# A change to a kernel

A Trainium2 kernel in Tile. Each change is traced through the code before it is run; then its result is given, and at the end why.

## The reference

~~~python
import math
import jax, jax.numpy as jnp
from jax import lax
import numpy as np
D_MODEL = 1024
BATCH = 1
SEQ = 512
DEPTH = 1
D_RNN = D_MODEL // 2
N_RNN_BLOCKS = 8
RNN_BLOCK = D_RNN // N_RNN_BLOCKS
CONV_WIDTH = 4
CONV_LEFT = 2
LRU_C = 8.0
N_ATTN_HEADS = 8
HEAD_DIM = 64
D_ATTN = N_ATTN_HEADS * HEAD_DIM
DILATED_PATTERNS = ((128, 1), (512, 4), (2048, 16))
Q_BLOCK = 128
N_BUCKETS = 32
MAX_DISTANCE = 1024
D_MIX = D_RNN + D_ATTN
D_IN = 2 * D_RNN + 3 * D_ATTN
D_FF = 4 * D_MODEL
EPS = 1e-6
NEG_INF = -1e30
kernel_name = "hybrid_rglru_dilated_attn_block"
def rms_norm(x, g):
    xf = x.astype(jnp.float32)
    y = xf * lax.rsqrt(jnp.mean(xf * xf, axis=-1, keepdims=True) + EPS)
    return (y * g.astype(jnp.float32)).astype(x.dtype)
def t5_bucket(rel):
    nb = N_BUCKETS // 2
    max_exact = nb // 2
    ret = jnp.where(rel > 0, nb, 0)
    n = jnp.abs(rel)
    nf = jnp.maximum(n, 1).astype(jnp.float32)
    large = max_exact + (jnp.log(nf / max_exact) / math.log(MAX_DISTANCE / max_exact)
                         * (nb - max_exact)).astype(jnp.int32)
    large = jnp.minimum(large, nb - 1)
    return ret + jnp.where(n < max_exact, n, large)
def centred_depthwise_conv(x, w, b):
    S = x.shape[1]
    xp = jnp.pad(x, ((0, 0), (CONV_LEFT, CONV_WIDTH - 1 - CONV_LEFT), (0, 0)))
    y = b
    for k in range(CONV_WIDTH):
        y = y + xp[:, k:k + S] * w[k]
    return y
def rg_lru(x, wa, ba, wx, bx, lam, reverse):
    B, S, _ = x.shape
    xb = x.reshape(B, S, N_RNN_BLOCKS, RNN_BLOCK)
    r = jax.nn.sigmoid((jnp.einsum('bsnc,ncd->bsnd', xb, wa).reshape(B, S, D_RNN) + ba).astype(jnp.float32))
    i = jax.nn.sigmoid((jnp.einsum('bsnc,ncd->bsnd', xb, wx).reshape(B, S, D_RNN) + bx).astype(jnp.float32))
    log_a = -LRU_C * jax.nn.softplus(-lam.astype(jnp.float32)) * r
    a = jnp.exp(log_a)
    b_in = jnp.sqrt(-jnp.expm1(2.0 * log_a)) * (i * x.astype(jnp.float32))
    def combine(c1, c2):
        a1, b1 = c1
        a2, b2 = c2
        return a1 * a2, a2 * b1 + b2
    _, h = lax.associative_scan(combine, (a, b_in), reverse=reverse, axis=1)
    return h
def dilated_attention(q, k, v, rel_bias):
    B, S, H, Dh = q.shape
    nb = S // Q_BLOCK
    scale = Dh ** -0.5
    pats = []
    for window, dil in DILATED_PATTERNS:
        half = window // (2 * dil)
        offs = jnp.arange(-half, half + 1, dtype=jnp.int32) * dil
        bias = rel_bias[t5_bucket(offs)].astype(jnp.float32).T
        pats.append((offs, bias))
    q_blocks = q.reshape(B, nb, Q_BLOCK, H, Dh).transpose(1, 0, 2, 3, 4)
    def one_block(args):
        qb, n = args
        pos = n * Q_BLOCK + jnp.arange(Q_BLOCK, dtype=jnp.int32)
        outs, lses = [], []
        for offs, bias in pats:
            kpos = pos[:, None] + offs[None, :]
            valid = (kpos >= 0) & (kpos < S)
            kidx = jnp.clip(kpos, 0, S - 1)
            kg = k[:, kidx]
            vg = v[:, kidx]
            logits = jnp.einsum('bqhd,bqjhd->bhqj', qb, kg).astype(jnp.float32) * scale
            logits = logits + bias[None, :, None, :]
            logits = jnp.where(valid[None, None], logits, NEG_INF)
            lse = jax.nn.logsumexp(logits, axis=-1)
            p = jnp.exp(logits - lse[..., None])
            outs.append(jnp.einsum('bhqj,bqjhd->bqhd', p.astype(v.dtype), vg).astype(jnp.float32))
            lses.append(lse)
        w = jax.nn.softmax(jnp.stack(lses, axis=0), axis=0)
        w = jnp.transpose(w, (0, 1, 3, 2))[..., None]
        o = jnp.sum(w * jnp.stack(outs, axis=0), axis=0)
        return o.astype(q.dtype)
    out = lax.map(one_block, (q_blocks, jnp.arange(nb, dtype=jnp.int32)))
    return out.transpose(1, 0, 2, 3, 4).reshape(B, S, H * Dh)
def setup_inputs(seed: int = 0) -> dict:
    key = jax.random.key(seed)
    ks = jax.random.split(key, 24)
    f32 = jnp.float32
    def nrm(k, shape, s):
        return jax.random.normal(k, shape, f32) * s
    def gain(k, shape):
        return 1.0 + 0.02 * jax.random.normal(k, shape, f32)
    def lam(k):
        u = jax.random.uniform(k, (DEPTH, D_RNN), f32, minval=0.9, maxval=0.999)
        s = u ** (1.0 / LRU_C)
        return jnp.log(s) - jnp.log1p(-s)
    return {
        "x": jax.random.normal(ks[0], (BATCH, SEQ, D_MODEL), f32),
        "attn_norm_g": gain(ks[1], (DEPTH, D_MODEL)),
        "w_in": nrm(ks[2], (DEPTH, D_MODEL, D_IN), D_MODEL ** -0.5),
        "conv_w": nrm(ks[3], (DEPTH, CONV_WIDTH, D_RNN), CONV_WIDTH ** -0.5),
        "conv_b": nrm(ks[4], (DEPTH, D_RNN), 0.01),
        "lru_wa_fwd": nrm(ks[5], (DEPTH, N_RNN_BLOCKS, RNN_BLOCK, RNN_BLOCK), RNN_BLOCK ** -0.5),
        "lru_ba_fwd": nrm(ks[6], (DEPTH, D_RNN), 0.01),
        "lru_wx_fwd": nrm(ks[7], (DEPTH, N_RNN_BLOCKS, RNN_BLOCK, RNN_BLOCK), RNN_BLOCK ** -0.5),
        "lru_bx_fwd": nrm(ks[8], (DEPTH, D_RNN), 0.01),
        "lru_lam_fwd": lam(ks[9]),
        "lru_wa_bwd": nrm(ks[10], (DEPTH, N_RNN_BLOCKS, RNN_BLOCK, RNN_BLOCK), RNN_BLOCK ** -0.5),
        "lru_ba_bwd": nrm(ks[11], (DEPTH, D_RNN), 0.01),
        "lru_wx_bwd": nrm(ks[12], (DEPTH, N_RNN_BLOCKS, RNN_BLOCK, RNN_BLOCK), RNN_BLOCK ** -0.5),
        "lru_bx_bwd": nrm(ks[13], (DEPTH, D_RNN), 0.01),
        "lru_lam_bwd": lam(ks[14]),
        "rel_bias": nrm(ks[15], (N_BUCKETS, N_ATTN_HEADS), 0.5),
        "norm_rnn_g": gain(ks[16], (DEPTH, D_RNN)),
        "norm_attn_g": gain(ks[17], (DEPTH, D_ATTN)),
        "w_out": nrm(ks[18], (DEPTH, D_MIX, D_MODEL), D_MIX ** -0.5),
        "mlp_norm_g": gain(ks[19], (DEPTH, D_MODEL)),
        "w_up": nrm(ks[20], (DEPTH, D_MODEL, D_FF), D_MODEL ** -0.5),
        "w_down": nrm(ks[21], (DEPTH, D_FF, D_MODEL), D_FF ** -0.5),
        "final_norm_g": gain(ks[22], (D_MODEL,)),
    }
def reference(x, attn_norm_g, w_in, conv_w, conv_b,
              lru_wa_fwd, lru_ba_fwd, lru_wx_fwd, lru_bx_fwd, lru_lam_fwd,
              lru_wa_bwd, lru_ba_bwd, lru_wx_bwd, lru_bx_bwd, lru_lam_bwd,
              rel_bias, norm_rnn_g, norm_attn_g, w_out,
              mlp_norm_g, w_up, w_down, final_norm_g):
    B, S, _ = x.shape
    for l in range(DEPTH):
        h = rms_norm(x, attn_norm_g[l])
        proj = h @ w_in[l]
        xr, gate, q, k, v = jnp.split(
            proj, [D_RNN, 2 * D_RNN, 2 * D_RNN + D_ATTN, 2 * D_RNN + 2 * D_ATTN], axis=-1)
        xr = centred_depthwise_conv(xr, conv_w[l], conv_b[l])
        h_f = rg_lru(xr, lru_wa_fwd[l], lru_ba_fwd[l], lru_wx_fwd[l], lru_bx_fwd[l], lru_lam_fwd[l], False)
        h_b = rg_lru(xr, lru_wa_bwd[l], lru_ba_bwd[l], lru_wx_bwd[l], lru_bx_bwd[l], lru_lam_bwd[l], True)
        y_rnn = (h_f + h_b).astype(x.dtype) * jax.nn.gelu(gate)
        qh = q.reshape(B, S, N_ATTN_HEADS, HEAD_DIM)
        kh = k.reshape(B, S, N_ATTN_HEADS, HEAD_DIM)
        vh = v.reshape(B, S, N_ATTN_HEADS, HEAD_DIM)
        y_attn = dilated_attention(qh, kh, vh, rel_bias)
        mix = jnp.concatenate([rms_norm(y_rnn, norm_rnn_g[l]), rms_norm(y_attn, norm_attn_g[l])], axis=-1)
        x = x + mix @ w_out[l]
        h = rms_norm(x, mlp_norm_g[l])
        x = x + jnp.square(jax.nn.relu(h @ w_up[l])) @ w_down[l]
    return rms_norm(x, final_norm_g)
_drawn_inputs = setup_inputs
def setup_inputs(seed=0):
    import zlib
    import numpy as np
    out = dict(_drawn_inputs(seed))
    spreads = {}
    factors = {'lru_ba_fwd': 41.056,
     'lru_bx_fwd': 31.713,
     'lru_ba_bwd': 41.651,
     'lru_bx_bwd': 30.773,
     'norm_rnn_g': 74.933,
     'norm_attn_g': 79.315,
     'mlp_norm_g': 14.172,
     'final_norm_g': 22.615}
    for name, (base, spread) in spreads.items():
        noise = np.random.default_rng([zlib.crc32(name.encode()), seed]).standard_normal(out[name].shape)
        drawn = base * np.exp(spread * noise) if base else spread * noise
        out[name] = __import__('jax').numpy.asarray(drawn.astype(out[name].dtype))
    for name, factor in factors.items():
        out[name] = (out[name] * factor).astype(out[name].dtype)
    return out
~~~

## The kernel

This version passes the check below.

~~~python
import math
from collections import deque
from contextlib import ExitStack
import numpy as np
import concourse.bass as bass
import concourse.tile as tile
from concourse import mybir
from concourse._compat import with_exitstack
from concourse.masks import make_identity
FT = mybir.dt.float32
FR = mybir.dt.float32r
AF = mybir.ActivationFunctionType
OP = mybir.AluOpType
P = 128
S = 512
D = 1024
KD = D // P
NH = 8
DH = 64
NBUCK = 32
MAXD = 1024
PATTERNS = ((128, 1), (512, 4), (2048, 16))
EPS = 1e-6
LRU_C = 8.0
NEG = -1e30
DFF = 4096
NF = DFF // P
PRE = 4
GA = 3
SC_V = (20, 22, 24, 26, 28, 30)
SC_G = (0, 2, 8, 10, 16, 18, 24, 26)
HF = NF // 2
VEC = {}
_o = 0
for _n, _w in (("ag", 8), ("w0", 4), ("w1", 4), ("w2", 4), ("w3", 4), ("cb", 4),
               ("ba0", 4), ("bx0", 4), ("ba1", 4), ("bx1", 4), ("lam", 8),
               ("yg", 8), ("mg", 8)):
    VEC[_n] = _o
    _o += _w
NVEC = _o
def bias_onehot():
    rel = np.arange(-(S - 1), S)
    m = np.zeros(rel.shape, np.int64)
    for window, dil in PATTERNS:
        half = window // (2 * dil)
        m += (rel % dil == 0) & (np.abs(rel) <= half * dil)
    nb = NBUCK // 2
    me = nb // 2
    n = np.abs(rel)
    nf = np.maximum(n, 1).astype(np.float32)
    large = me + (np.log(nf / np.float32(me)) / np.float32(math.log(MAXD / me))
                  * np.float32(nb - me)).astype(np.int32)
    large = np.minimum(large, nb - 1)
    bucket = np.where(rel > 0, nb, 0) + np.where(n < me, n, large)
    oh = np.zeros((NBUCK + 1, 2 * S), np.float32)
    oh[NBUCK, :] = NEG
    idx = np.arange(rel.size)
    keep = m > 0
    oh[bucket[keep], idx[keep]] = 1.0
    oh[NBUCK, idx[keep]] = np.log(m[keep].astype(np.float64)).astype(np.float32)
    return oh
@with_exitstack
def hybrid_kernel(ctx: ExitStack, tc, xw, xT, w_in, w_v, w_out, w_up, w_dn, gates, vecs, rel, onehot, fg, out):
    nc = tc.nc
    consts = ctx.enter_context(tc.tile_pool(name="consts", bufs=1))
    big = ctx.enter_context(tc.tile_pool(name="big", bufs=1))
    stream = ctx.enter_context(tc.tile_pool(name="stream", bufs=3))
    work = ctx.enter_context(tc.tile_pool(name="work", bufs=1))
    dram = ctx.enter_context(tc.tile_pool(name="dram", bufs=1, space=bass.MemoryType.DRAM))
    psum = ctx.enter_context(tc.tile_pool(name="psum", bufs=1, space=bass.MemoryType.PSUM))
    ctx.enter_context(tc.manual_schedule(engines={nc.tensor.engine, nc.scalar.engine, nc.vector.engine, nc.gpsimd.engine}))
    act = nc.scalar.activation
    stt = nc.vector.scalar_tensor_tensor
    NG = 49
    def g_(name, dt=FT, shape=(P, S)):
        return work.tile(list(shape), dt, name=name, tag="g", bufs=NG)
    def small(name, w):
        return work.tile([P, w], FT, name=name, tag="sm%d" % w, bufs=8)
    def ps_(name, tag):
        return psum.tile([P, S], FT, name=name, tag=tag, bufs={"pj": 4, "gs": 2, "et": 2}[tag])
    def f(t):
        return t.bitcast(FT)
    vt = consts.tile([P, NVEC], FT, name="vt")
    nc.scalar.dma_start(vt, vecs)
    def vec(n, i):
        return vt[:, VEC[n] + i:VEC[n] + i + 1]
    ones = consts.tile([P, P], FT, name="ones")
    nc.vector.memset(ones, 1.0)
    epsb = consts.tile([P, 1], FT, name="epsb")
    nc.vector.memset(epsb, EPS)
    ident = consts.tile([P, P], FT, name="ident")
    make_identity(nc, ident)
    mhalf = consts.tile([P, 4], FT, name="mhalf")
    nc.gpsimd.memset(mhalf, -0.5)
    warm = consts.tile([P, 1], FT, name="warm")
    act(warm, epsb, AF.Exp)
    pwarm = ps_("pwarm", "et")
    for _ in range(6):
        nc.tensor.matmul(pwarm[:, :P], lhsT=ones, rhs=ones, start=True, stop=True)
    def softplus_consts():
        ts, tt = nc.gpsimd.tensor_scalar, nc.gpsimd.tensor_tensor
        lam = vt[:, VEC["lam"]:VEC["lam"] + 8]
        e8, sp, z, z2, pl = [small(n, 8) for n in ("e8", "sp8", "z8", "z28", "pl8")]
        cneg = consts.tile([P, 8], FT, name="cneg")
        chalf = consts.tile([P, 8], FT, name="chalf")
        stt(e8, lam, -1.0, lam, op0=OP.mult, op1=OP.max)
        nc.vector.tensor_scalar(sp, lam, -1.0, 0.0, op0=OP.mult, op1=OP.max)
        yield
        act(e8, e8, AF.Exp, scale=-1.0)
        yield
        nc.vector.tensor_scalar(z, e8, 2.0, None, op0=OP.add)
        nc.vector.reciprocal(z, z)
        tt(z, z, e8, op=OP.mult)
        tt(z2, z, z, op=OP.mult)
        ts(pl, z2, 1.0 / 19, 1.0 / 17, op0=OP.mult, op1=OP.add)
        for c in (15, 13, 11, 9, 7, 5, 3, 1):
            if c == 7:
                yield
            tt(pl, pl, z2, op=OP.mult)
            ts(pl, pl, 1.0 / c, None, op0=OP.add)
        tt(pl, pl, z, op=OP.mult)
        ts(pl, pl, 2.0, None, op0=OP.mult)
        tt(sp, pl, sp, op=OP.add)
        ts(cneg, sp, -LRU_C, None, op0=OP.mult)
        ts(chalf, sp, 0.5 * LRU_C, None, op0=OP.mult)
        yield cneg, chalf
    spc = softplus_consts()
    next(spc)
    chunks = []
    chunks.extend([None] * 3)
    chunks.append(w_in[3])
    for kp in range(4):
        chunks.append(w_v[kp])
    for ct in range(4, 8):
        chunks.append(w_in[ct])
    for p in range(4):
        chunks.append(w_in[8 + p])
        chunks.append(w_in[12 + p])
    for h in range(2):
        for c in range(4):
            chunks.append(w_out[h, c])
    for h in range(2):
        for ff in range(HF):
            chunks.append(w_up[h * HF + ff])
        for n in range(2):
            for kk in range(HF // 2):
                chunks.append(w_dn[h, n, kk])
    C_V, C_G, C_QK, C_WO, C_UP = 4, 8, 12, 20, 28
    raws, splits = {}, {}
    st = {"rc": 0}
    def emit_dma(i):
        if i < len(chunks):
            r = stream.tile([P, 1024], FT, name="wraw", tag="wraw", bufs=3)
            nc.sync.dma_start(r, chunks[i])
            raws[i] = r
    def conv_hi(i):
        if i < len(chunks):
            hi = stream.tile([P, 1024], FR, name="whi", tag="whi", bufs=4)
            act(hi, raws[i], AF.Copy)
            splits[i] = (hi,)
    def conv_lo(i):
        if i < len(chunks):
            r = raws.pop(i)
            lo = stream.tile([P, 1024], FR, name="wlo", tag="wlo", bufs=4)
            nc.vector.tensor_tensor(lo, r, f(splits[i][0]), op=OP.subtract)
            splits[i] += (lo,)
        emit_dma(i + 3)
    def feed(c, k):
        if k == 2:
            conv_hi(c + 3)
        elif k == 4:
            conv_lo(c + 3)
    def mm3(o, a, b, first, last):
        nc.tensor.matmul(o, lhsT=a[0], rhs=b[0], start=first, stop=False)
        nc.tensor.matmul(o, lhsT=a[0], rhs=b[1], start=False, stop=False)
        nc.tensor.matmul(o, lhsT=a[1], rhs=b[0], start=False, stop=last)
    gwr = {}
    def gate_load(t):
        gwr[t] = g_("gwr")
        nc.sync.dma_start(gwr[t], gates[t])
    h_hi = big.tile([P, KD, S], FR, name="h_hi", tag="bigA")
    h_lo = big.tile([P, KD, S], FR, name="h_lo", tag="bigB")
    XW = S + 3 * P
    xwt, w3 = [], []
    for k in range(KD):
        if 4 <= k < 7:
            xwt.append(stream.tile([P, 1024], FT, name="wraw", tag="wraw", bufs=3)[:, :XW])
        else:
            xwt.append(work.tile([P, XW], FT, name="tw", tag="tw", bufs=4))
        if k == 0:
            nc.sync.dma_start(xwt[0][:, :S], xw[0][:, :S])
            nc.sync.dma_start(xwt[0][:, S:], xw[0][:, S:])
        else:
            nc.sync.dma_start(xwt[k], xw[k])
    sqx = {}
    def cvx(k):
        x, w = xwt[k][:, :S], xwt[k][:, S:]
        act(h_hi[:, k, :], x, AF.Copy, scale=vec("ag", k))
        hi, lo = g_("w3h", FR), g_("w3l", FR)
        act(hi[:, :3 * P], w, AF.Copy)
        stt(h_lo[:, k, :], x, vec("ag", k), f(h_hi)[:, k, :], op0=OP.mult, op1=OP.subtract)
        nc.vector.tensor_tensor(lo[:, :3 * P], w, f(hi)[:, :3 * P], op=OP.subtract)
        w3.append((hi, lo))
    def sq(k):
        sqx[k] = g_("sqx")
        act(sqx[k], xwt[k][:, :S], AF.Square)
    def addsq(k):
        nc.vector.tensor_tensor(sqx[0], sqx[0], sqx.pop(k), op=OP.add)
    cvx(0)
    next(spc)
    sq(0)
    next(spc)
    for k in range(1, KD):
        cvx(k)
        sq(k)
        if k >= 2:
            addsq(k - 1)
    emit_dma(3)
    for t in range(4):
        gate_load(t)
    emit_dma(4)
    addsq(7)
    emit_dma(5)
    def hk(k):
        return (h_hi[:, k, :], h_lo[:, k, :])
    def wk(c, k):
        if c < 3:
            return tuple(t[:, c * P:(c + 1) * P] for t in w3[k])
        hi, lo = splits[c]
        return (hi[:, k * P:(k + 1) * P], lo[:, k * P:(k + 1) * P])
    pxr = {t: ps_("pxr", "pj") for t in range(3)}
    for k in range(KD):
        for t in range(3):
            mm3(pxr[t], wk(t, k), hk(k), k == 0, k == KD - 1)
    def fan(t, c, n, w):
        base = t[:, c:c + 1]
        return bass.AP(tensor=base.tensor, offset=base.offset, ap=[base.ap[0]] + ([[1, n]] if n > 1 else []) + [[0, w]])
    def rows_of(cols, tag):
        pr = ps_("prow", tag)
        for tt in range(4):
            nc.tensor.transpose(pr[:, tt * P:(tt + 1) * P], cols(tt), ident)
        return pr
    def rstd_cols(ssc, n):
        v = small("rv", 4)
        nc.vector.tensor_scalar(v, ssc, 1.0 / n, EPS, op0=OP.mult, op1=OP.add)
        r = consts.tile([P, 4], FT, name="rcol_%d" % st["rc"])
        st["rc"] += 1
        nc.gpsimd.tensor_tensor(r, v, mhalf, op=OP.pow)
        return r
    def row_tile(cols, tag):
        pr = rows_of(lambda tt: fan(cols, tt, 1, P), tag)
        r = g_("rrow")
        act(r, pr, AF.Copy)
        return r
    def col_sums(ss, tag):
        pc = ps_("pcs", tag)
        for tt in range(4):
            nc.tensor.matmul(pc[:, tt:tt + 1], lhsT=ss[:, tt * P:(tt + 1) * P], rhs=ones[:, 0:1], start=True, stop=True)
        return pc[:, 0:4]
    ssx = sqx[0]
    relt = consts.tile([NBUCK + 1, NH], FT, name="relt")
    nc.scalar.dma_start(relt, rel)
    oht = [work.tile([NBUCK + 1, S], FT, name="oht", tag="g", bufs=NG) for _ in range(2)]
    for i in range(2):
        nc.scalar.dma_start(oht[i], onehot[:, i * S:(i + 1) * S])
    nbd = dram.tile([NH, 2 * S], FT, name="nbd")
    def bias_prep():
        for i in range(2):
            pbz = ps_("pbias", "pj")
            nc.tensor.matmul(pbz[0:NH, :], lhsT=relt, rhs=oht[i], start=True, stop=True)
            nbs = g_("nbs", shape=(NH, S))
            nc.vector.tensor_scalar(nbs, pbz[0:NH, :], -1.0, None, op0=OP.mult)
            nc.scalar.dma_start(nbd[:, i * S:(i + 1) * S], nbs)
    tws = {}
    def load_tw(h):
        t = work.tile([P, 896], FT, name="tw", tag="tw", bufs=4)
        ap = bass.AP(tensor=nbd.tensor, offset=nbd.offset + h * 2 * S, ap=[[1, P], [1, 896]])
        nc.sync.dma_start(t, ap)
        tws[h] = t
    xc, xch, xcl, gt = {}, {}, {}, {}
    gwt, gact = {}, {}
    def gate_weights(t):
        raw = gwr.pop(t)
        hi, lo = g_("gwh", FR), g_("gwl", FR)
        act(hi, raw, AF.Copy)
        nc.gpsimd.tensor_tensor(lo, raw, f(hi), op=OP.subtract)
        gwt[t] = (hi, lo)
    xrt = {}
    def conv_a(t, pp):
        xr = g_("xr")
        nc.vector.tensor_tensor(xr, pp, rstd, op=OP.mult)
        c = g_("xc")
        act(c, xr, AF.Identity, scale=vec("w2", t), bias=vec("cb", t))
        xrt[t], xc[t] = xr, c
    def conv_b(t):
        xr, c = xrt.pop(t), xc[t]
        stt(c[:, 2:], xr[:, :S - 2], vec("w0", t), c[:, 2:], op0=OP.mult, op1=OP.add)
        stt(c[:, 1:], xr[:, :S - 1], vec("w1", t), c[:, 1:], op0=OP.mult, op1=OP.add)
        stt(c[:, :S - 1], xr[:, 1:], vec("w3", t), c[:, :S - 1], op0=OP.mult, op1=OP.add)
    def conv_h(t):
        xch[t] = g_("xch", FR)
        act(xch[t], xc[t], AF.Copy)
    def conv_c(t):
        xcl[t] = g_("xcl", FR)
        nc.vector.tensor_tensor(xcl[t], xc[t], f(xch[t]), op=OP.subtract)
    def lru_gate(t, m):
        hi, lo = gwt[t]
        pg = ps_("pg", "pj")
        sl = slice(m * P, (m + 1) * P)
        mm3(pg, (hi[:, sl], lo[:, sl]), (xch[t], xcl[t]), True, True)
        o = g_("ga")
        act(o, pg, AF.Sigmoid, bias=vec(("ba0", "bx0", "ba1", "bx1")[m], t))
        gact[t, m] = o
    def lru_x(t):
        for m in (1, 3):
            o = gact[t, m]
            nc.vector.tensor_tensor(o, o, xc[t], op=OP.mult)
        del gwt[t], xc[t], xch[t], xcl[t]
    lru_a, lru_t = {}, {}
    def lru_exp(t):
        for d in range(2):
            r = gact[t, 2 * d]
            a = g_("la")
            act(a, r, AF.Exp, scale=cneg[:, d * 4 + t:d * 4 + t + 1])
            act(r, r, AF.Tanh, scale=chalf[:, d * 4 + t:d * 4 + t + 1])
            lru_a[t, d] = a
    def lru_sqrt(t):
        for d in range(2):
            act(gact[t, 2 * d], gact[t, 2 * d], AF.Sqrt)
    def lru_gelu(t):
        act(gt[t], gt[t], AF.Gelu_apprx_tanh)
    def scan_ops(t):
        hs = []
        def one(d):
            def pre():
                r, ix, a = gact[t, 2 * d], gact.pop((t, 2 * d + 1)), lru_a[t, d]
                stt(r, a, 1.0, r, op0=OP.add, op1=OP.mult)
                nc.vector.tensor_tensor(ix, ix, r, op=OP.mult)
                hs.append(ix)
            def run():
                r, ix, a = gact.pop((t, 2 * d)), hs.pop(), lru_a.pop((t, d))
                if d == 0:
                    nc.vector.tensor_tensor_scan(r, a, ix, 0.0, op0=OP.mult, op1=OP.add)
                else:
                    nc.vector.tensor_tensor_scan(r[:, ::-1], a[:, ::-1], ix[:, ::-1], 0.0, op0=OP.mult, op1=OP.add)
                hs.append(r)
            return [pre, run]
        ops = one(0)
        p1, r1 = one(1)
        def pre1():
            keep = hs.pop()
            p1()
            hs.append(keep)
            hs[0], hs[1] = hs[1], hs[0]
        def keep_hs():
            r1()
            scanned[t] = hs
        return ops + [pre1, keep_hs]
    scanned = {}
    def scan_ops_end(t):
        def both():
            hs, g = scanned.pop(t), gt.pop(t)
            nc.vector.tensor_tensor(hs[0], hs[0], hs[1], op=OP.add)
            nc.vector.tensor_tensor(g, g, hs[0], op=OP.mult)
            yrnn[t] = g
        return both
    ycat = {}
    ssy = {}
    pend = {}
    def y_sq(y, half):
        pend[half] = g_("ysq")
        act(pend[half], y, AF.Square)
    def y_add(half):
        q = pend.pop(half)
        if half in ssy:
            nc.vector.tensor_tensor(ssy[half], ssy[half], q, op=OP.add)
        else:
            ssy[half] = q
    def y_hi(k, y):
        ycat[k] = (g_("yh", FR), g_("yl", FR))
        act(ycat[k][0], y, AF.Copy, scale=vec("yg", k))
    def y_lo(k, y):
        hi, lo = ycat[k]
        stt(lo, y, vec("yg", k), f(hi), op0=OP.mult, op1=OP.subtract)
    yrnn = {}
    rr = {}
    rc = {}
    def rnn_cols():
        rc[0] = rstd_cols(col_sums(ssy[0], "et"), S)
    def rnn_rows():
        rr[0] = row_tile(rc[0], "et")
    def rnn_scaled(*ts):
        for t in ts:
            nc.vector.tensor_tensor(yrnn[t], yrnn[t], rr[0], op=OP.mult)
    def rnn_split(*ts):
        for t in ts:
            y_hi(t, yrnn[t])
        for t in ts:
            y_lo(t, yrnn.pop(t))
    def proj_thunks(c, tag, done):
        o = {}
        def mk(k):
            def run():
                if k == 0:
                    o["p"] = ps_("pp", tag)
                mm3(o["p"], wk(c, k), hk(k), k == 0, k == KD - 1)
                feed(c, k)
                if k == KD - 1:
                    done(o["p"])
            return run
        return [mk(k) for k in range(KD)]
    def gate_evac(t, p):
        g = g_("gt")
        nc.vector.tensor_tensor(g, p, rstd, op=OP.mult)
        gt[t] = g
    def weave(main, sub, first, step):
        for n, th in enumerate(main):
            th()
            if sub and n >= first and (n - first) % step == 0:
                sub.popleft()()
    pxr[3] = ps_("pxr", "pj")
    def xmm(ks):
        for k in ks:
            mm3(pxr[3], wk(3, k), hk(k), k == 0, k == KD - 1)
    conv_hi(3)
    conv_lo(3)
    gate_weights(0)
    rcol = rstd_cols(col_sums(ssx, "et"), D)
    conv_hi(4)
    gate_weights(1)
    cneg, chalf = next(spc)
    xmm((0, 1))
    xmm((2,))
    conv_lo(4)
    rstd = row_tile(rcol, "et")
    conv_a(0, pxr[0])
    conv_a(1, pxr[1])
    gate_weights(2)
    xmm((3, 4))
    conv_b(0)
    conv_h(0)
    conv_a(2, pxr[2])
    gate_weights(3)
    conv_hi(5)
    xmm((5, 6))
    conv_b(1)
    conv_h(1)
    conv_c(0)
    xmm((7,))
    conv_a(3, pxr[3])
    conv_c(1)
    pv = {}
    vtag = {0: "et", 2: "gs", 3: "gs", 1: "et"}
    steps = [(k, tt) for k in range(KD) for tt in (0, 2, 3, 1)]
    for n, (k, tt) in enumerate(steps):
        c = C_V + k // 2
        if k == 0:
            pv[tt] = ps_("pv", vtag[tt])
        hi, lo = splits[c]
        sl = slice((k % 2) * S, (k % 2 + 1) * S)
        tsl = slice(tt * P, (tt + 1) * P)
        mm3(pv[tt], (h_hi[:, k, tsl], h_lo[:, k, tsl]), (hi[:, sl], lo[:, sl]), k == 0, k == KD - 1)
        if n >= 16:
            feed(c, n % 8)
        if n in (8, 11, 14):
            conv_hi({8: 6, 11: 7, 14: 8}[n])
        if n in (9, 12, 15):
            conv_lo({9: 6, 12: 7, 15: 8}[n])
        if n >= GA and n < GA + 12 and (n - GA) % 3:
            t, m = (n - GA) // 3, 2 * ((n - GA) % 3 - 1)
            lru_gate(t, m)
            lru_gate(t, m + 1)
        if n == 0:
            conv_lo(5)
            conv_b(2)
        if n == 2:
            conv_b(3)
        if n == GA + 1:
            conv_h(2)
            conv_c(2)
        if n == GA + 2:
            conv_h(3)
            conv_c(3)
        if n - GA in (11, 12, 14, 15):
            lru_x({11: 0, 12: 1, 14: 2, 15: 3}[n - GA])
        if n - GA in (12, 13, 20, 22):
            lru_exp({12: 0, 13: 1, 20: 2, 22: 3}[n - GA])
        if n - GA in (16, 17, 27, 28):
            lru_sqrt({16: 0, 17: 1, 27: 2, 28: 3}[n - GA])
        if n == 18:
            bias_prep()
            load_tw(0)
            load_tw(1)
        if n == 19:
            scans = deque()
            for t in range(4):
                scans.extend(scan_ops(t)[:4])
        if n in SC_V:
            scans.popleft()()
    vs = big.tile([P, 4, S], FT, name="vs", tag="bigC")
    last = [scan_ops_end(t) for t in range(4)]
    def gate_done(t):
        def run(p):
            gate_evac(t, p)
        return run
    gsteps = [th for t in range(4) for th in proj_thunks(C_G + t, "pj", gate_done(t))]
    for n, th in enumerate(gsteps):
        th()
        if n in SC_G:
            scans.popleft()()
        if n in (7, 9, 15, 17):
            tt = {7: 0, 9: 2, 15: 3, 17: 1}[n]
            act(vs[:, tt, :], pv[tt], AF.Copy, scale=rcol[:, tt:tt + 1])
        if n >= 8 and n % 8 == 3:
            lru_gelu(n // 8 - 1)
    qs, ks = {}, {}
    def q_evac(p, pp):
        t = g_("qraw")
        stt(t[:, ::-1], pp, -(DH ** -0.5), rstd, op0=OP.mult, op1=OP.mult)
        qs[p] = t
    def k_evac(p, pp):
        t = g_("kraw")
        nc.vector.tensor_tensor(t, pp, rstd, op=OP.mult)
        ks[p] = t
    et, en, zs = {}, {}, {}
    psq = {}
    def att_s(p, qt):
        c0 = P * qt
        psq[p] = [ps_("ps", "gs") for _ in range(2)]
        for e in range(2):
            r = slice(64 * e, 64 * e + 64)
            nc.tensor.matmul(psq[p][e], lhsT=qs[p][r, c0:c0 + P], rhs=ks[p][r, :], start=True, stop=True)
    def att_e(p, qt):
        if qt == 0:
            en[2 * p], en[2 * p + 1] = [], []
            zs[p] = small("zz", 8)
        pss = psq.pop(p)
        c0 = P * qt
        for e in range(2):
            h = 2 * p + e
            t = g_("e")
            mn = small("mn", 1)
            nc.vector.tensor_tensor_reduce(t, pss[e], tws[h][:, c0:c0 + S], 1.0, 3.0e38, OP.add, OP.min, mn)
            act(t, t, AF.Exp, scale=-1.0, bias=mn, accum_out=zs[p][:, 2 * qt + e:2 * qt + e + 1])
            en[h].append(t)
        if qt == 3:
            del qs[p], ks[p], tws[2 * p], tws[2 * p + 1]
    def att_t(h, jt):
        pt = ps_("pt", "et")
        for qt in range(4):
            nc.tensor.transpose(pt[:, qt * P:(qt + 1) * P], en[h][qt][:, jt * P:(jt + 1) * P], ident)
        t = g_("ett")
        act(t, pt, AF.Copy)
        et[h, jt] = t
        if jt == 3:
            del en[h]
    pav, zrow, rzbs = {}, {}, {}
    def att_z(p):
        rz = small("rz", 8)
        nc.vector.reciprocal(rz, zs.pop(p))
        rzb = g_("rzb")
        nc.vector.tensor_copy(rzb, fan(rz, 0, 8, DH))
        rzbs[p] = rzb
    def att_r(p):
        rzb = rzbs.pop(p)
        pr = rows_of(lambda tt: rzb[:, tt * P:(tt + 1) * P], "et")
        zrow[p] = g_("zrow")
        act(zrow[p], pr, AF.Copy)
    def att_av(p, jts):
        if 0 in jts:
            pav[p] = ps_("pav", "pj")
        for jt in jts:
            for e in range(2):
                a = slice(64 * e, 64 * e + 64)
                h = 2 * p + e
                nc.tensor.matmul(pav[p][a, :], lhsT=vs[:, jt, h * DH:(h + 1) * DH], rhs=et.pop((h, jt)),
                                 start=jt == 0, stop=jt == 3)
        if 3 in jts:
            y = g_("yp")
            nc.vector.tensor_tensor(y[:, ::-1], pav.pop(p), zrow.pop(p), op=OP.mult)
            y_sq(y, 1)
            y_hi(4 + p, y)
            y_lo(4 + p, y)
            y_add(1)
    def q_thunks(p, is_k, tag="pj"):
        c = C_QK + 2 * p + is_k
        o = {}
        def mk(k):
            def run():
                if k == 0:
                    o["p"] = ps_("pqk", tag)
                mm3(o["p"], wk(c, k), hk(k), k == 0, k == KD - 1)
                feed(c, k)
                if k == KD - 1:
                    (k_evac if is_k else q_evac)(p, o["p"])
            return run
        return [mk(k) for k in range(KD)]
    x1 = {}
    def wok(c, j, k):
        hi, lo = splits[c]
        sl = slice((j * 4 + k) * P, (j * 4 + k + 1) * P)
        return hi[:, sl], lo[:, sl]
    def wo_thunks(half, c2):
        c = C_WO + half * 4 + c2
        o = {}
        def mk(j, k):
            def run():
                if k == 0:
                    o["p"] = ps_("pwo", "pj")
                mm3(o["p"], wok(c, j, k), ycat[half * 4 + k], k == 0, k == 3)
                feed(c, 4 * j + k)
                if k == 3:
                    cc = 2 * c2 + j
                    nc.vector.tensor_tensor(x1[cc], x1[cc], o["p"], op=OP.add)
            return run
        return [mk(j, k) for j in range(2) for k in range(4)]
    for n, th in enumerate(q_thunks(0, 0) + q_thunks(0, 1)):
        th()
        if n == 3:
            lru_gelu(3)
        if scans and n in (1, 5):
            scans.popleft()()
    fillers = deque()
    def fill(n):
        for _ in range(n):
            if fillers and fillers[0] is None:
                fillers.popleft()
                load_x()
            if fillers:
                fillers.popleft()()
    for p in range(1, 4):
        fillers.extend(q_thunks(p, 0) + q_thunks(p, 1))
    fillers.append(None)
    for c2 in range(4):
        fillers.extend(wo_thunks(0, c2))
    def load_x():
        xb = big.tile([P, KD, S], FT, name="x1", tag="bigA")
        for cc in range(KD):
            x1[cc] = xb[:, cc, :]
            nc.sync.dma_start(x1[cc], xT[cc])
    def rnn_end(t):
        last[t]()
    def rnn_sq(t):
        y_sq(yrnn[t], 0)
    fill(PRE)
    assert not scans
    early = {(0, 2): [lambda: rnn_sq(0)],
             (0, 3): [lambda: y_add(0), lambda: rnn_sq(1)],
             (1, 0): [lambda: y_add(0), lambda: rnn_sq(2)],
             (1, 1): [lambda: y_add(0), lambda: rnn_sq(3)],
             (1, 2): [lambda: y_add(0)]}
    late = {(0, 0): [lambda: rnn_end(0)], (0, 1): [lambda: rnn_end(1)],
            (0, 2): [lambda: rnn_end(2)], (0, 3): [lambda: rnn_end(3)],
            (1, 2): [rnn_cols], (1, 3): [rnn_rows, lambda: rnn_scaled(0, 1)],
            (2, 0): [lambda: rnn_split(0, 1), lambda: rnn_scaled(2, 3)],
            (2, 1): [lambda: rnn_split(2, 3)]}
    for i in range(5):
        for u in range(4):
            if i < 4:
                att_s(i, u)
                if u == 0 and i < 3:
                    load_tw(2 * i + 2)
                if u == 2 and i < 3:
                    load_tw(2 * i + 3)
            if i >= 1:
                att_t(2 * i - 2, u)
                att_t(2 * i - 1, u)
            if i < 4:
                att_e(i, u)
            if u == 2 and i >= 1:
                att_av(i - 1, (0, 1))
            if u == 0 and i >= 2:
                att_av(i - 2, (2, 3))
            if u == 0 and i >= 1:
                att_z(i - 1)
            for e in early.pop((i, u), ()):
                e()
            fill(2)
            if u == 1 and i >= 1:
                att_r(i - 1)
            fill(2)
            for e in late.pop((i, u), ()):
                e()
    fill(8)
    assert not fillers and not scans
    h2h = big.tile([P, KD, S], FR, name="h2h", tag="bigB")
    h2l = big.tile([P, KD, S], FR, name="h2l", tag="bigC")
    pw = {}
    tags = ["gs", "gs", "pj", "pj", "pj", "pj", "et", "et"]
    def wo_b(cc, k):
        c = C_WO + 4 + cc // 2
        if k == 0:
            pw[cc] = ps_("pwo", tags[cc])
        mm3(pw[cc], wok(c, cc % 2, k), ycat[4 + k], k == 0, k == 3)
    def wo_x(cc):
        t = g_("wot")
        nc.vector.tensor_tensor(t, pw[cc], rr[1], op=OP.mult)
        nc.vector.tensor_tensor(x1[cc], x1[cc], t, op=OP.add)
        act(h2h[:, cc, :], x1[cc], AF.Copy, scale=vec("mg", cc))
    def wo_l(cc):
        stt(h2l[:, cc, :], x1[cc], vec("mg", cc), f(h2h)[:, cc, :], op0=OP.mult, op1=OP.subtract)
    c = C_WO + 4
    wo_b(0, 0)
    wo_b(0, 1)
    conv_hi(c + 3)
    att_av(3, (2, 3))
    wo_b(0, 2)
    for k in range(3):
        wo_b(1, k)
    wo_b(2, 0)
    conv_lo(c + 3)
    cs = col_sums(ssy[1], "et")
    rc1 = rstd_cols(cs, S)
    wo_b(2, 1)
    wo_b(2, 2)
    wo_b(0, 3)
    wo_b(1, 3)
    rr[1] = row_tile(rc1, "et")
    conv_hi(c + 4)
    wo_b(2, 3)
    wo_x(0)
    wo_x(1)
    conv_lo(c + 4)
    wo_l(0)
    for k in range(4):
        wo_b(3, k)
    wo_x(2)
    wo_l(1)
    conv_hi(c + 5)
    wo_x(3)
    wo_l(2)
    for k in range(4):
        wo_b(4, k)
    conv_lo(c + 5)
    wo_x(4)
    wo_l(3)
    for k in range(4):
        wo_b(5, k)
    conv_hi(c + 6)
    wo_x(5)
    conv_lo(c + 6)
    wo_l(4)
    for k in range(4):
        wo_b(6, k)
    wo_x(6)
    wo_l(5)
    for k in range(4):
        wo_b(7, k)
    wo_x(7)
    wo_l(6)
    wo_l(7)
    fgt = [g_("fgt") for _ in range(2)]
    for n in range(2):
        nc.sync.dma_start(fgt[n], bass.AP(tensor=fg.tensor, offset=fg.offset + n * S, ap=[[0, P], [1, S]]))
    x1n, ssn = {}, {}
    for tt in range(4):
        for n in range(2):
            x1n[tt, n] = None
    r2 = {}
    def x1_transpose(tt, n):
        pt = ps_("pxt", "gs")
        for j in range(4):
            nc.tensor.transpose(pt[:, j * P:(j + 1) * P], x1[4 * n + j][:, tt * P:(tt + 1) * P], ident)
        t = g_("x1n")
        act(t, pt, AF.Copy)
        x1n[tt, n] = t
        s = small("ssn", 1)
        scr = g_("scr")
        act(scr, t, AF.Square, accum_out=s)
        ssn[tt, n] = s
        if n == 1:
            r = consts.tile([P, 1], FT, name="r2_%d" % tt)
            nc.vector.tensor_tensor(r, ssn[tt, 0], s, op=OP.add)
            nc.vector.tensor_scalar(r, r, 1.0 / D, EPS, op0=OP.mult, op1=OP.add)
            nc.vector.reciprocal(r, r)
            r2[tt] = r
    amat = {}
    def h2k(k):
        return (h2h[:, k, :], h2l[:, k, :])
    def up_evac(ff, p):
        r = g_("relu")
        act(r, p, AF.Relu)
        nc.vector.tensor_tensor(r, r, r, op=OP.mult)
        hi, lo = g_("ah", FR), g_("al", FR)
        act(hi, r, AF.Copy)
        nc.vector.tensor_tensor(lo, r, f(hi), op=OP.subtract)
        amat[ff] = (hi, lo)
    sso, xf = {}, {}
    def fin_half(tt, n):
        s = small("sso", 1)
        scr = g_("scr")
        act(scr, x1n[tt, n], AF.Square, accum_out=s)
        sso[tt, n] = s
    def fin(tt):
        r = small("rf", 1)
        nc.vector.tensor_tensor(r, sso[tt, 0], sso[tt, 1], op=OP.add)
        act(r, r, AF.Sqrt, scale=1.0 / D, bias=epsb)
        nc.vector.reciprocal(r, r)
        o = g_("ot")
        act(o, xf[tt], AF.Copy, scale=r)
        nc.scalar.dma_start(out[tt * P:(tt + 1) * P, 0:S], o)
        o = g_("ot")
        stt(o, x1n[tt, 1], r, fgt[1], op0=OP.mult, op1=OP.mult)
        nc.sync.dma_start(out[tt * P:(tt + 1) * P, S:], o)
    for half in range(2):
        c0 = C_UP + half * 32
        start = 0
        if half == 0:
            start = 3
            pu = [ps_("pu", "pj") for _ in range(start)]
            for k in range(KD):
                for i in range(start):
                    mm3(pu[i], wk(c0 + i, k), h2k(k), k == 0, k == KD - 1)
                    if i == 0:
                        feed(c0, k)
            conv_hi(c0 + 4)
            conv_lo(c0 + 4)
            for i in (0, 1):
                up_evac(i, pu[i])
            conv_hi(c0 + 5)
            conv_lo(c0 + 5)
            up_evac(2, pu[2])
        for ff in range(start, HF):
            p = ps_("pu", "pj")
            for k in range(KD):
                mm3(p, wk(c0 + ff, k), h2k(k), k == 0, k == KD - 1)
                feed(c0 + ff, k)
            up_evac(ff, p)
            if half == 0 and 4 <= ff < 12:
                x1_transpose((ff - 4) // 2, ff % 2)
        for n in range(2):
            dtag = ("gs", "gs", "et", "et") if n == 0 else ("pj",) * 4
            pd = [ps_("pd", dtag[tt]) for tt in range(4)]
            def dmm(kk, tt):
                hi, lo = splits[c0 + HF + n * 8 + kk // 2]
                sl = slice((kk % 2) * S, (kk % 2 + 1) * S)
                ts = slice(tt * P, (tt + 1) * P)
                ah, al = amat[kk]
                mm3(pd[tt], (ah[:, ts], al[:, ts]), (hi[:, sl], lo[:, sl]), kk == 0, kk == HF - 1)
            def devac(tt):
                stt(x1n[tt, n], pd[tt], r2[tt], x1n[tt, n], op0=OP.mult, op1=OP.add)
                if half == 1:
                    fin_half(tt, n)
                    if n == 0:
                        xf[tt] = g_("xf")
                        nc.vector.tensor_tensor(xf[tt], x1n[tt, 0], fgt[0], op=OP.mult)
                    else:
                        fin(tt)
            ntail = 8 if (half == 1 and n == 1) else 2
            for kk in range(HF - ntail):
                for tt in range(4):
                    dmm(kk, tt)
                    feed(c0 + HF + n * 8 + kk // 2, 4 * (kk % 2) + tt)
            if ntail == 8:
                conv_hi(len(chunks) - 1)
                conv_lo(len(chunks) - 1)
            for tt in range(4):
                for kk in range(HF - ntail, HF):
                    dmm(kk, tt)
                if ntail == 2:
                    feed(c0 + HF + n * 8 + 7, 2 * tt)
                devac(tt)
def kernel(**inputs):
    import concourse.bacc as _bacc
    import concourse.tile as _tile
    from concourse.bass_utils import run_bass_kernel_spmd as _run
    a = {n: np.asarray(v) for n, v in inputs.items()}
    cont = np.ascontiguousarray
    def cols(v):
        return v.reshape(-1, P).T
    arrs = {}
    wi = a["w_in"][0]
    xT = a["x"][0].T.reshape(KD, P, S)
    arrs["xw"] = cont(np.concatenate([xT, wi[:, :3 * P].reshape(KD, P, 3 * P)], axis=2))
    arrs["xT"] = cont(xT)
    arrs["w_in"] = cont(wi[:, :2048].reshape(KD, P, 16, P).transpose(2, 1, 0, 3).reshape(16, P, 1024))
    arrs["w_v"] = cont(wi[:, 2048:].reshape(4, 2, P, S).transpose(0, 2, 1, 3).reshape(4, P, 1024))
    arrs["w_out"] = cont(a["w_out"][0].reshape(2, 4, P, 4, 2, P).transpose(0, 3, 2, 4, 1, 5).reshape(2, 4, P, 1024))
    arrs["w_up"] = cont(a["w_up"][0].reshape(KD, P, NF, P).transpose(2, 1, 0, 3).reshape(NF, P, 1024))
    arrs["w_dn"] = cont(a["w_down"][0].reshape(2, 8, 2, P, 2, S).transpose(0, 4, 1, 3, 2, 5).reshape(2, 2, 8, P, 1024))
    g = np.zeros((4, P, 4, P), np.float32)
    for m, n in enumerate(("lru_wa_fwd", "lru_wx_fwd", "lru_wa_bwd", "lru_wx_bwd")):
        w = a[n][0].reshape(4, 2, DH, DH)
        for b in range(2):
            g[:, b * DH:(b + 1) * DH, m, b * DH:(b + 1) * DH] = w[:, b]
    arrs["gates"] = g.reshape(4, P, 4 * P)
    v = {"ag": a["attn_norm_g"][0], "cb": a["conv_b"][0],
         "ba0": a["lru_ba_fwd"][0], "bx0": a["lru_bx_fwd"][0],
         "ba1": a["lru_ba_bwd"][0], "bx1": a["lru_bx_bwd"][0],
         "lam": np.concatenate([a["lru_lam_fwd"][0], a["lru_lam_bwd"][0]]),
         "yg": np.concatenate([a["norm_rnn_g"][0], a["norm_attn_g"][0]]),
         "mg": a["mlp_norm_g"][0]}
    for k in range(4):
        v["w%d" % k] = a["conv_w"][0, k]
    arrs["vecs"] = cont(np.concatenate([cols(v[n]) for n in VEC], axis=1))
    arrs["rel"] = cont(np.concatenate([a["rel_bias"], np.ones((1, NH), np.float32)], axis=0))
    arrs["onehot"] = bias_onehot()
    arrs["fg"] = cont(a["final_norm_g"].reshape(1, D))
    nc = _bacc.Bacc("TRN2", target_bir_lowering=False, num_devices=1)
    feed, args = {}, []
    for n, arr in arrs.items():
        feed["in_%s_dram" % n] = arr
        args.append(nc.dram_tensor("in_%s_dram" % n, arr.shape, mybir.dt.from_np(arr.dtype),
                                   kind="ExternalInput").ap())
    args.append(nc.dram_tensor("out_0_dram", (S, D), FT, kind="ExternalOutput").ap())
    with _tile.TileContext(nc) as tc:
        hybrid_kernel(tc, *args)
    r = _run(nc, [feed], core_ids=[0])
    return r.results[0]["out_0_dram"].reshape(1, S, D)
~~~

## The check

Each version is built for the chip and then run in the instruction-level simulator with its race detector on. The run must end, and the outputs must be finite and agree with the reference within bounds. A version can fail by a data race, a semaphore race, a deadlock, NaN or inf, wrong values, a read of memory that it has not written, or a refusal by the build. The simulator fills memory that was never written with NaN and refuses most reads of bytes that still belong to an earlier tile. Tile gives a tile its slot at its first write; tiles of one tag take their slots in the order in which the code first writes them, while other ready work may be reordered; a deadlock over slots is found when the kernel is built.

## Change 1, to the kernel above

~~~diff
--- before.py
+++ after.py
@@ -26,7 +26,7 @@
 DFF = 4096
 NF = DFF // P
 PRE = 4
-GA = 3
+GA = 5
 SC_V = (20, 22, 24, 26, 28, 30)
 SC_G = (0, 2, 8, 10, 16, 18, 24, 26)
 HF = NF // 2
~~~

### Trace

1. One hunk: `GA = 3` becomes `GA = 5`. GA is used only in the V-projection loop, `for n, (k, tt) in enumerate(steps)`. It places `lru_gate`, `conv_h/conv_c` for t=2,3, `lru_x`, `lru_exp` and `lru_sqrt`. The tiles touched are tag "g" tiles (xch, xcl, ga, la) and tag "pj" PSUM tiles (pg). No shape changes. `SC_V`, `bias_prep` at n=18 and the scan queue at n=19 stay fixed.

2. Loop range: `steps` has KD × 4 = 8 × 4 = 32 entries, so n runs 0 to 31.

3. Gates: the test is n ≥ 5, n < 17 and (n-5) % 3 nonzero. At n=6,7 t=0 runs with m=0,1 then 2,3; at n=9,10 t=1; at n=12,13 t=2; at n=15,16 t=3. Does each input exist in time? xch/xcl for t=0,1 are written before the loop. `conv_h(2); conv_c(2)` come at n=6 and those of t=3 at n=7, after `conv_b(2)` at n=0 and `conv_b(3)` at n=2. Every input is written before its matmul.

4. `lru_x`: offsets 11, 12, 14, 15 give n=16, 17, 19, 20 for t=0..3. The gates of t=0 are complete at n=7 and those of t=3 at n=16, so each product finds its gact entries, and `del gwt[t], xc[t], ...` comes after the last gate of that t.

5. `lru_exp`: offsets 12, 13, 20, 22 give n=17, 18, 25, 27. All four run inside the loop, each after its gates.

6. `lru_sqrt`: offsets 16, 17, 27, 28 give n=21, 22, 32, 33. With GA=3 they were 19, 20, 30, 31, ending exactly on the last trip. Now 32 and 33 lie beyond n=31. Is there another call for t=2 or t=3? The later loops call `lru_gelu`, `scans.popleft()()` and the attention functions; `lru_sqrt` appears nowhere else. The square roots for t=2 and t=3 are therefore never issued.

7. Order for t=0: `scans` is filled at n=19 and `SC_V` pops at 20, 22, 24, 26, 28, 30. The pop at n=20 is `pre` for (t=0, d=0): `stt(r, a, 1.0, r, op0=OP.add, op1=OP.mult)`, then `ix *= r`. Its a and tanh come from n=17, but the Sqrt of gact[0,0] now comes at n=21. That product uses tanh without the root. The late Sqrt then rewrites r, which `run` at n=22 uses only as the scan's output. Direction 1 of t=0 is read by `pre1` at n=24, after the root. For t=1 the root at n=22 precedes its `pre` at n=28.

8. Effect on values: the code forms sqrt(1-a²) as (1+a)·sqrt(tanh(-log a/2)). `lru_exp` writes tanh into r and `lru_sqrt` takes the root. Without it the input factor is (1+a)·tanh, which equals 1-a. For a=0.9 that is 0.1 in place of about 0.436. Both directions of t=2,3, half of the 512 recurrent channels, and the forward direction of t=0 are affected. The later RMS norm divides by one scale per token over all channels, so it cannot undo a factor that differs by channel and by a.

9. Could the run stop in Python first? At n=21 `lru_sqrt(0)` reads gact[0,0], which `run` pops at n=22, so the key exists. t=2 begins its scan at the ninth pop, the third of `SC_G`, n=8 of the next loop; its la tiles were written at n=25. The pops still total 6 + 8 + 2 = 16, so `assert not scans` holds.

10. Could the slots deadlock? The most held of the lru state is 8 gwt + 12 xc/xch/xcl + 16 ga = 36 "g" tiles, just before `lru_x(0)`. With GA=3 the same 36 stood at that relative place. With 2 oht and rstd that is 39 of 49. Afterwards `lru_x` frees 5 per t, against 2 la per `lru_exp` and 2 nbs at n=18. The "pj" tiles keep their order: pg up to n=16, pbias at n=18.

11. Could NaN arise? Sqrt at n=21 sees (a+1)·tanh of a nonnegative argument, since chalf and the sigmoid are both nonnegative. Values stay finite. The in-place accesses are on whole Tile tiles, so the engines are ordered by its dependency tracking, and ACT's root at n=21 waits only on VectorE work already issued.

12. Weighing: the missing roots for t=2,3 are certain on every schedule, and the early product of t=0 adds to them. Nothing earlier stops the build or the run. The forecast is finite but wrong output.

Verdict before the run: it gives wrong values (chance of passing: 2 in 100).

### Result

The version gave wrong values.

~~~text
output 0 (1, 512, 1024): relative error 5.786e-01 (under 2e-2 is asked for); farthest at (0, 182, 143): -7.624460697174072 for 56.48036193847656
~~~

## Trying a fix

Steps 6 and 7 found this fault: with `GA = 5` two `lru_sqrt` calls miss the 32-entry loop and that of t=0 follows its first `pre`. Wrong input factors in half the channels explain relative error 5.786e-01 and -7.62 for 56.48 at (0, 182, 143).

~~~diff
--- before.py
+++ after.py
@@ -486,6 +486,6 @@
         if n - GA in (12, 13, 20, 22):
             lru_exp({12: 0, 13: 1, 20: 2, 22: 3}[n - GA])
-        if n - GA in (16, 17, 27, 28):
-            lru_sqrt({16: 0, 17: 1, 27: 2, 28: 3}[n - GA])
+        if n - GA in (14, 15, 25, 26):
+            lru_sqrt({14: 0, 15: 1, 25: 2, 26: 3}[n - GA])
         if n == 18:
             bias_prep()
~~~

The roots return to n=19, 20, 30 and 31, after `lru_exp` at 17, 18, 25 and 27 and before each tile's `pre` at 20, 28 and in the next loop. `GA = 5` still delays the gates. The in-place roots take no slot, and the failing version already built and ran with the later gates, so the 49 "g" slots should hold. The remaining risk is a second value fault hidden by the large error, but every other use was found in order. Chance of passing: 96 in 100.

The patched version passed the check.

The run confirms that with the roots at n=19, 20, 30 and 31 the output agrees with the reference; it does not separate the two faults, and the patched version was not run on a chip. The patch cures the fault. It gives up the delay of the roots, while gates, `lru_x` and `lru_exp` stay delayed. "in half the channels" is short: the forward direction of t=0 adds 128. Popping the scans later, with the last two roots moved into the gate loop before the `pre` of t=2 at n=8, would be another repair (not run).

## Why change 1 failed

The code's own formula decides the case: the scan input needs (1+a)·sqrt(tanh) = sqrt(1-a²), so each in-place root must be issued, and before the `pre` that reads it. Dependency tracking orders the accesses that are issued, in the order written; it cannot supply a missing one. Before the change, `GA = 3` kept both conditions. A chip would run the same program, without those roots, so it would be harmed too (not run).

The trace in hindsight. Step 6 decided it, with step 7 for the order of t=0; steps 8 and 9 hold when recomputed. The result closes the doubts in steps 9 to 11: no build stop, slot deadlock or NaN was reported first. It does not separate the shares of the two faults. The patched version has neither, and its pass with the later gates bears out the conclusion of step 10 that the slots suffice, not its count. The 36 is an upper count: the release of a tile depends on its accessors, and the `gwh`, `gwl`, `xch` and `xcl` tiles of t=0..2 have their last reads in the gates at n=7, 10 and 13, before `lru_x(0)`.

To carry over. When a constant shifts work keyed to a loop index, recompute every offset against the loop's last trip and against each producer and consumer that keeps its own fixed index; a skipped step that updates a tile in place can leave finite, wrong data.
